# A change to a kernel

A Trainium2 kernel in raw Bass. Each change is traced through the code before it is run; then its result is given, and at the end why.

## The inputs

From the reference program:

~~~python
D_MODEL = 1024
BATCH = 1
SEQ = 256
DEPTH = 2
MIX_WIDTH = D_MODEL // 2
N_BRANCH = 3
A_HEAD_DIM = 64
A_HEADS = MIX_WIDTH // A_HEAD_DIM
A_WIDTH = A_HEADS * A_HEAD_DIM
A_RANK_W = 64
A_RANK_A = 64
A_RANK_G = 128
A_GN_EPS = 64e-5
B_KEY_DIM = 128
B_VAL_DIM = 128
B_HEADS = MIX_WIDTH // B_VAL_DIM
B_WIDTH = B_HEADS * B_VAL_DIM
B_CHUNK = 64
C_HEAD_DIM = 64
C_HEADS = MIX_WIDTH // C_HEAD_DIM
C_KV_HEADS = 2
C_WIDTH = C_HEADS * C_HEAD_DIM
IDX_HEADS = 4
IDX_DIM = C_HEAD_DIM
TOPK_MAX = 256
Q_BLOCK = 128
ROPE_THETA = 10000.0
D_FF = 2816
CONV_WIDTH = 3
NORM_EPS = 1e-6
A_COLS = 3 * A_WIDTH + A_RANK_W + A_RANK_A + A_RANK_G
B_COLS = 4 * B_WIDTH
C_COLS = C_WIDTH + 2 * C_KV_HEADS * C_HEAD_DIM + IDX_HEADS * IDX_DIM + IDX_DIM + IDX_HEADS
GATE_COLS = N_BRANCH * D_MODEL
IN_COLS = A_COLS + B_COLS + C_COLS + GATE_COLS
F32 = jnp.float32
FOX_HEADS = 8
FOX_HEAD_DIM = 64
MLA_HEADS = 8
MLA_Q_RANK = 256
MLA_KV_RANK = 128
MLA_NOPE_DIM = 64
MLA_ROPE_DIM = 32
def setup_inputs(seed=0):
    out = dict(first_inputs(seed))
    for name, value in second_inputs(seed + 1).items():
        if name != "x":
            out[name + "_2"] = value
    return out
def setup_inputs(seed=0):
    import zlib
    import numpy as np
    out = dict(_drawn_inputs(seed))
    spreads = {}
    factors = {'a_gn_g': 3.747,
     'a_gn_b': 3.289,
     'b_gn_g': 3.392,
     'b_gate_2': 2.734,
     'mla_q_norm_2': 4.513}
    for name, (base, spread) in spreads.items():
        noise = np.random.default_rng([zlib.crc32(name.encode()), seed]).standard_normal(out[name].shape)
        drawn = base * np.exp(spread * noise) if base else spread * noise
        out[name] = jnp.asarray(drawn.astype(out[name].dtype))
    for name, factor in factors.items():
        out[name] = (out[name] * factor).astype(out[name].dtype)
    return out
~~~

## The kernel

This version passes the check below. Parts that the changes do not touch are left out, as marked.

~~~python
from contextlib import ExitStack
import numpy as np
import concourse.bass as bass
from concourse import mybir
F32 = mybir.dt.float32
I32 = mybir.dt.int32
ALU = mybir.AluOpType
ACT = mybir.ActivationFunctionType
AX_X = mybir.AxisListType.X
P = 128
T = 256
NBLK = T // P
D = 1024
KT = D // P
DEPTH = 2
D_FF = 2816
MIX = 512
MT_ = MIX // P
HEADS = 8
HD = 64
# ... lines 21 to 24 left out
LEVELS = (1, 2, 4, 8, 16, 32, 64)
# ... lines 26 to 29 left out
GN_EPS = 64e-5
KAPPA = float(np.exp(-0.5))
W_SCALE = 256.0
# ... lines 33 to 35 left out
PART_X = 1.0 / (W_SCALE * X_SCALE)
# ... lines 37 to 49 left out
    at, out = 0, {}
# ... lines 51 to 62 left out
FFN_JOBS = [PAIR] * 22 + [ROWS] * 11
# ... lines 64 to 68 left out
GATES_AT1 = 21
# ... lines 70 to 109 left out
    def __init__(self, nc):
        self.nc, self.by_name, self.stack = nc, {}, ExitStack()
# ... lines 112 to 120 left out
def linker(eng, sig, own):
    count = {}
    def say(ins, name):
        count[name] = count.get(name, 0) + 1
        ins.then_inc(sig(name), 1)
        eng.wait_ge(sig(name), count[name])
    def link(ins):
        say(ins, own)
    def need(name, n=1):
        eng.wait_ge(sig(name), n)
    return link, say, need
class Memory:
    def __init__(self, nc, ctx):
        def sb(name, shape, dt=F32):
            return ctx.enter_context(nc.sbuf_tensor(name, shape, dt))
        self.ring = sb("weight_ring", [P, RING, SLOT])
        self.w_high = sb("weights_high", [P, RING, SLOT], F16)
        self.w_low = sb("weights_low", [P, RING, SLOT], F16)
        self.proj = sb("projected", [P, P_TILES, T])
        self.scratch = sb("scratch", [P, 64 * 256])
        self.h = sb("residual", [P, KT, T])
        self.u_high = sb("normed_high", [P, KT, T], F16)
        self.u_low = sb("normed_low", [P, KT, T], F16)
        self.y = sb("branch_out", [P, 3 * MT_, T])
        self.par = sb("parameters", [P, N_PAR])
        self.small_w = sb("small_weights", [P, 2560])
        self.const = sb("constants", [P, N_CONST])
        self.mla_cos = sb("mla_cos", [P, T])
        self.mla_sin = sb("mla_sin", [P, T])
        self.ps = ctx.enter_context(nc.psum_tensor("banks", [P, 8, 512], F32))
        self.gates = self.scratch[:, 40 * 256:64 * 256].rearrange("p (a t) -> p a t", t=T)
        self.beside_gates = self.scratch[:, 0:40 * 256]
    def c(self, name, width=P):
        return self.const[:, CC[name]:CC[name] + width]
class Cutter:
    def __init__(self, buffer):
        self.buffer, self.at = buffer, 0
# ... lines 158 to 167 left out
class Stream:
    def __init__(self, mem, dram, jobs, full):
        self.mem, self.dram, self.jobs, self.full = mem, dram, jobs, full
# ... lines 171 to 185 left out
    def high(self, act, nc, sig, g, used):
# ... lines 187 to 189 left out
        nc.scalar.activation(self.part(self.mem.w_high, g), self.part(self.mem.ring, g), ACT.Copy,
                             scale=W_SCALE).then_inc(sig("highs"), 1)
# ... lines 192 to 199 left out
        at = slice(k * n + c0, k * n + c0 + m)
# ... lines 201 to 206 left out
def split(nc, act, dve, sig, x, high, low, scale, name, n):
    if act is not None:
        nc.scalar.activation(high, x, ACT.Copy, scale=scale).then_inc(sig(name + "_high"), 1)
# ... lines 210 to 213 left out
def flat(ap):
    return ap.rearrange("p a t -> p (a t)")
class Norm:
    def __init__(self, mem, cut, gain):
        self.mem, self.gain = mem, gain
        self.sq, self.rstd, self.u = cut(KT, T), cut(T), cut(KT, T)
    def squares(self, nc, link, say, need):
        V, h, sq = nc.vector, self.mem.h, self.sq
        link(V.tensor_tensor(sq[:, 0:4, :], h[:, 0:4, :], h[:, 0:4, :], ALU.mult))
        need("upper_squares", 1)
        link(V.tensor_tensor(sq[:, 0:4, :], sq[:, 0:4, :], sq[:, 4:8, :], ALU.add))
        link(V.tensor_tensor(sq[:, 0:2, :], sq[:, 0:2, :], sq[:, 2:4, :], ALU.add))
        say(V.tensor_tensor(sq[:, 0, :], sq[:, 0, :], sq[:, 1, :], ALU.add), "squares")
# ... lines 227 to 229 left out
    def sum(self, pe, sig):
        pe.wait_ge(sig("squares"), 1)
# ... lines 232 to 237 left out
    def root(self, act, nc, sig, say):
        act.wait_ge(sig("mean_square"), 1)
        say(nc.scalar.activation(self.rstd, self.rstd, ACT.Sqrt), "root")
    def scale(self, dve, nc, sig, link, say, out=None):
        dve.wait_ge(sig("root"), 1)
        link(nc.vector.reciprocal(self.rstd, self.rstd))
        dst = self.u if out is None else out
        for k in range(KT):
            gain = self.mem.par[:, self.gain + k:self.gain + k + 1]
            say(nc.vector.scalar_tensor_tensor(out=dst[:, k, :], in0=self.mem.h[:, k, :],
                                               scalar=gain, in1=self.rstd, op0=ALU.mult,
                                               op1=ALU.mult), "normed")
            if out is None and k:
                self.pair(nc, sig, k - 1, dve=dve)
        if out is None:
            self.pair(nc, sig, KT - 1, dve=dve)
    def pair(self, nc, sig, k, act=None, dve=None):
        mem = self.mem
        split(nc, act, dve, sig, self.u[:, k, :], mem.u_high[:, k, :], mem.u_low[:, k, :],
              X_SCALE, "u", k + 1)
    def highs(self, act, nc, sig):
        for k in range(KT):
            act.wait_ge(sig("normed"), k + 1)
            self.pair(nc, sig, k, act=act)
def project_stage(nc, mem, sig, stream, layer, groups, first, gain, loads, beside):
    norm = Norm(mem, Cutter(mem.scratch), gain)
# ... lines 264 to 269 left out
    with nc.Block() as block:
# ... lines 271 to 296 left out
        def _(act):
# ... lines 298 to 306 left out
            for i, grp in enumerate(groups):
# ... lines 308 to 312 left out
                ins.then_inc(sig("bank_free"), 1)
# ... lines 314 to 322 left out
            def need(name, n=1):
                pe.wait_ge(sig(name), n)
# ... lines 325 to 347 left out
class Gates:
    def __init__(self, mem, stream, layer, first, a, b, banks, plan, first_banks=()):
        self.mem, self.stream, self.layer = mem, stream, layer
        self.jobs = list(range(a, b))
        tiles, self.first = 2 * len(self.jobs), first
        self.banks = (first_banks + banks * tiles)[:tiles]
        assert sum(plan) == 2 * len(self.jobs)
        self.slots = [range(sum(plan[:k]), sum(plan[:k + 1])) for k in range(len(plan))]
# ... lines 356 to 359 left out
    def high(self, act, nc, sig, n):
# ... lines 361 to 363 left out
        nc.scalar.activation(raw, raw, ACT.Copy, scale=W_SCALE).then_inc(sig("scaled"), 1)
# ... lines 365 to 375 left out
    def tensor(self, pe, sig, slot):
        mem = self.mem
        for i in self.slots[slot] if slot < len(self.slots) else ():
            n = i // 2
            if i % 2 == 0:
                pe.wait_ge(sig("lows"), n + 1)
            before = [t for t in range(i) if self.banks[t] == self.banks[i]]
            if before:
                pe.wait_ge(sig("gates_out"), before[-1] + 1)
            for k in range(KT):
                mm = product(pe, self.bank(i),
                             self.stream.weight(self.first + self.jobs[n], k, i % 2 * P, P),
                             mem.u_high[:, k, :], mem.u_low[:, k, :], k == 0, k == KT - 1)
            mm.then_inc(sig("gate_done"), 1)
    def out(self, act, nc, sig, i):
        act.wait_ge(sig("gate_done"), i + 1)
        nc.scalar.activation(self.mem.gates[:, 2 * self.jobs[0] + i, :], self.bank(i), ACT.Copy,
                             scale=PART_X).then_inc(sig("gates_out"), 1)
# ... lines 394 to 396 left out
    def scalar(self, act, nc, sig, slot):
        for i in self.slots[slot] if slot < len(self.slots) else ():
            if i:
                self.out(act, nc, sig, i - 1)
            if i % 2 == 0 and i // 2 + 2 < len(self.jobs):
                self.high(act, nc, sig, i // 2 + 2)
    def end(self, act, nc, sig):
        self.out(act, nc, sig, 2 * len(self.jobs) - 1)
def merge_stage(nc, mem, sig, stream, layer, first, bias):
    y_pair = mem.proj[:, 0:3 * MT_, :].bitcast(F16)
    m_pair = mem.proj[:, 3 * MT_:3 * MT_ + KT, :].bitcast(F16)
    cut = Cutter(mem.beside_gates)
# ... lines 409 to 414 left out
    def open_gates(act, br):
        gates = mem.gates[:, KT * br:KT * (br + 1), :]
# ... lines 417 to 423 left out
        ins.then_inc(sig("gates_open"), 1)
# ... lines 425 to 514 left out
def ffn_stage(nc, mem, sig, stream, layer, first, gain, conv, factor, loads=()):
    cut = Cutter(mem.scratch)
    norm = Norm(mem, cut, gain)
    RB = 3
# ... lines 519 to 529 left out
    with nc.Block() as block:
# ... lines 531 to 539 left out
        def _(act):
# ... lines 541 to 547 left out
            for j in range(PAIRS):
# ... lines 549 to 551 left out
                if conv:
# ... lines 553 to 558 left out
                    ins.then_inc(sig("tap_now"), 1)
# ... lines 560 to 563 left out
                else:
                    say(nc.scalar.activation(sg[:, j % RB, :], half(j, 0), ACT.Sigmoid,
                                             scale=PART_X), "gate_sigmoid")
# ... lines 567 to 573 left out
        def _(dve):
# ... lines 575 to 586 left out
            for j in range(PAIRS):
                if conv:
                    need("tap_now", j + 1)
                    for lag in (1, 2):
                        for n in range(2):
                            col = (2 - lag) * 44 + j + 22 * n
                            ins = nc.vector.scalar_tensor_tensor(
# ... lines 594 to 602 left out
                    s, gate, val = sg[:, j % RB, :], c[:, j % RB, 0, :], c[:, j % RB, 1, :]
# ... lines 604 to 651 left out
def final_norm_stage(nc, mem, sig, gain, store=None):
    norm = Norm(mem, Cutter(mem.scratch), gain)
    with nc.Block() as block:
# ... lines 655 to 668 left out
        if store is not None:
            @block.sync
            def _(sp):
                sp.wait_ge(sig("normed"), KT)
# ... lines 673 to 675 left out
class Solver:
    def __init__(self, mem, mt, t, tt, x, c):
        self.mem, self.mt, self.t, self.tt, self.x, self.c = mem, mt, t, tt, x, c
    def pool(self, pool, nc, sig, n):
        mem, LV = self.mem, len(LEVELS)
        pool.wait_ge(sig("mt_ready"), n + 1)
        for lv in range(LV):
            c = self.x if lv == 0 else self.c
            if lv > 1:
                pool.wait_ge(sig("c_used"), n * LV + lv)
            mask = mem.c("levels", LV * P)[:, lv * P:(lv + 1) * P]
            for g in range(2):
                hs = slice(4 * g, 4 * g + 4)
# ... lines 689 to 695 stand in the diff
            mm = pe.transpose(mem.ps[:, h // 4, (h % 4) * P:(h % 4 + 1) * P], self.x[:, h, :],
                              mem.c("ident"))
        mm.then_inc(sig("c_used"), 1)
        pe.wait_ge(sig("masked"), n + 1)
        for lv in range(1, LV):
            pe.wait_ge(sig("c_ready"), 2 * (n * LV + lv + 1))
            for g in range(2):
                pe.wait_ge(sig("t_ready"), 2 * (n * (LV) + lv - 1) + g + 1)
# ... lines 704 to 707 left out
            for g in range(2):
                pe.wait_ge(sig("x_ready"), 2 * (n * (LV - 1) + lv - 1) + g + 1)
                for h in range(4 * g, 4 * g + 4):
                    at = slice((h % 4) * P, (h % 4 + 1) * P)
                    mm = pe.matmul(mem.ps[:, 2 + g, at], self.x[:, h, :], self.tt[:, h, :],
                                   start=True, stop=True)
                    if lv < LV - 1:
# ... lines 715 to 721 stand in the diff
                if g == 0:
                    act.wait_ge(sig("x_summed"), n * (LV - 1) + lv)
                else:
# ... lines 725 to 731 stand in the diff
            return buffer[:, 4 * g:4 * g + 4, :]
        def bank(b):
            return mem.ps[:, b, :].rearrange("p (h t) -> p h t", h=4)
        dve.wait_ge(sig("c_used"), n * LV + 1)
        for g in range(2):
            link(nc.vector.tensor_tensor(four(self.t, g), bank(g), eye, ALU.add))
            say(nc.vector.tensor_tensor(four(self.tt, g), four(self.x, g), eye, ALU.add), "t_ready")
        for lv in range(1, LV):
            for g in range(2):
                dve.wait_ge(sig("growth_summed"), 2 * (n * (LV - 1) + lv - 1) + g + 1)
                if lv < LV - 1:
                    link(nc.vector.tensor_tensor(four(self.t, g), four(self.t, g), bank(4 + g),
# ... lines 744 to 749 stand in the diff
        cut = Cutter(mem.scratch)
        self.z = z = [cut(MT_, T) for _ in range(8)]
        self.ar = cut(MT_, 4, 2, HD)
# ... lines 753 to 758 stand in the diff
        self.mixed = cut.buffer[:, 0:14 * T].rearrange("p (a t) -> p a t", a=14)
        self.vector = {9: [self.shift_low_rank], 10: [self.shift], 11: [self.keys_squared],
                       13: [self.decays_summed], 14: [self.decays_centred],
                       15: [self.keys_guarded, self.keys_mixed], 16: [self.bonus_products],
                       17: [self.keys_unit], 18: [self.bonus_values, self.operands_near],
                       19: [self.operands_far], 20: [self.operands_state], "end": []}
        self.scalar = {8: [self.low_rank_in], 10: [self.gates_of_a], 13: [self.exps],
                       14: [self.keys_root], "end": []}
        self.tensor = {9: [self.low_rank_up], 11: [self.keys_sum], 15: [self.bonus_sum], "end": []}
    def two(self, b):
        return self.mem.ps[:, b:b + 2, :].rearrange("p a (b t) -> p (a b) t", t=T)
    def col(self, name, i):
        return self.mem.par[:, C1[name] + i:C1[name] + i + 1]
# ... lines 772 to 775 left out
        V, mixed, a_all = self.nc.vector, self.mixed, self.mem.proj[:, 0:14, :]
# ... lines 777 to 780 left out
    def shift(self, link, say, need, tiles=tuple(range(12))):
# ... lines 782 to 787 left out
        V, z = self.nc.vector, self.z
# ... lines 789 to 795 left out
        V, z = self.nc.vector, self.z
# ... lines 797 to 801 left out
        V, z = self.nc.vector, self.z
# ... lines 803 to 806 left out
    def decays_centred(self, link, say, need):
        V, z, mids, b1 = self.nc.vector, self.z, self.mids, slice(P, T)
# ... lines 809 to 818 left out
        V, z, one_ka = self.nc.vector, self.z, self.one_ka
# ... lines 820 to 827 left out
        V = self.nc.vector
# ... lines 829 to 834 left out
        say(self.nc.vector.tensor_tensor(self.bonus, self.two(4), self.p_v, ALU.mult), "bonus")
    def operands_near(self, link, say, need):
        V, z, ar, q64 = self.nc.vector, self.z, self.ar, self.q64
        need("exps", 7)
        link(V.scalar_tensor_tensor(out=ar.rearrange("p a q r t -> p (a q) r t")[:, :, 0, :],
                                    in0=q64(z[2]), scalar=-1.0, in1=q64(z[6]),
                                    op0=ALU.mult, op1=ALU.mult))
# ... lines 842 to 846 left out
        V = self.nc.vector
# ... lines 848 to 852 left out
    def operands_state(self, link, say, need):
        V, z, p_r, p_k = self.nc.vector, self.z, self.p_r, self.p_k
        b0, b1 = slice(0, P), slice(P, T)
# ... lines 856 to 858 left out
        link(V.scalar_tensor_tensor(out=p_k[:, :, b1], in0=z[2][:, :, b1], scalar=-1.0,
                                    in1=z[4][:, :, b1], op0=ALU.mult, op1=ALU.mult))
    def low_rank_in(self, link, say, need):
        need("shifted", 2)
        A, wa, gd = self.nc.scalar.activation, self.wa, self.gd
        link(A(wa[0:HD, :], wa[0:HD, :], ACT.Tanh))
        say(A(gd, gd, ACT.Sigmoid), "low_rank_ready")
    def gates_of_a(self, link, say, need):
        need("shifted", 14)
        need("up_summed", 3)
        A = self.nc.scalar.activation
# ... lines 870 to 879 left out
    def exps(self, link, say, need):
        A, z, b0, b1 = self.nc.scalar.activation, self.z, slice(0, P), slice(P, T)
        need("sums_centred", 1)
        say(A(flat(z[6]), flat(z[6]), ACT.Exp, scale=-KAPPA), "exps")
        say(A(flat(z[7]), flat(z[5]), ACT.Exp, scale=-KAPPA), "exps")
        say(A(flat(z[5]), flat(z[5]), ACT.Exp, scale=KAPPA), "exps")
# ... lines 886 to 902 left out
    def head_sums(self, pe, b, src, name):
        for i in range(2):
            mm = pe.matmul(self.mem.ps[:, b + i, :], self.mem.c("bones"),
                           flat(src[:, 2 * i:2 * i + 2, :]), start=True, stop=True)
        mm.then_inc(self.sig(name), 1)
    def keys_sum(self, pe, need):
        need("decay_sigmoid", 4)
        need("kk_squares", 1)
        self.head_sums(pe, 2, self.bt, "kk_sum")
    def bonus_sum(self, pe, need):
        need("a_sigmoid", 4)
        need("rk", 4)
        self.head_sums(pe, 4, self.kt, "bonus_sum")
def rwkv_stage(nc, mem, sig, rwkv, gates):
    z, ar, bt, kt, btp, ktp = rwkv.z, rwkv.ar, rwkv.bt, rwkv.kt, rwkv.btp, rwkv.ktp
# ... lines 918 to 929 stand in the diff
        @block.sync
        def _(sp):
            gates.sync(sp, sig)
        @block.vector
# ... lines 934 to 939 stand in the diff
            say(V.tensor_copy(kh_t, ps[:, 7, :]), "by_token")
            for n in range(NBLK):
                for kind, (seen_a, seen_r) in enumerate(((mt, qb), (ak, qk))):
                    for i, j in enumerate(BANK_ORDER):
                        need("pairs_summed", n * 8 + kind * 4 + i + 1)
                        src = ps[:, 4 * kind + j, :].rearrange("p (h q r t) -> p h q r t", h=2, q=2, r=2)
                        for r, (dst, mask) in enumerate(((seen_a, "strict"), (seen_r, "incl"))):
                            m = mem.c(mask).rearrange("p (q t) -> p q t", q=2).unsqueeze(1)
                            ins = V.tensor_tensor(
                                dst[:, 2 * j:2 * j + 2, :].rearrange("p h (q t) -> p h q t", q=2),
                                src[:, :, :, r, :], m.to_broadcast([P, 2, 2, HD]), ALU.mult)
                            if (kind, j, r) == (1, 3, 1):
                                say(ins, "masked")
                            elif (kind, j, r) == (0, 3, 0):
# ... lines 954 to 996 stand in the diff
            for n in range(NBLK):
                solver.pool(pool, nc, sig, n)
            gates.lows(pool, nc, sig)
        @block.tensor
        def _(pe):
            def need(name, n=1):
                pe.wait_ge(sig(name), n)
            for i in range(MT_):
                for n in range(NBLK):
                    pe.transpose(ps[:, 4 + n, i * P:(i + 1) * P], p_v[:, i, n * P:(n + 1) * P],
                                 mem.c("ident"))
# ... lines 1008 to 1011 left out
            def of_head(by_token, s, n=0):
                at = n * MIX + (2 * (s % 4) + s // 4) * HD
                return by_token[:, at:at + HD]
            def v_t(n, s):
                return of_head(flat(p_v), s, n)
            for n in range(NBLK):
                if n:
                    need("state", 1)
                for kind, (near, far) in enumerate(((bt, btp), (kt, ktp))):
                    for h in HEAD_ORDER:
                        o = ps[:, 4 * kind + h // 2, (h % 2) * T:(h % 2 + 1) * T]
                        for q, left in enumerate((near, far)):
                            mm = pe.matmul(o[:, q * P:(q + 1) * P],
                                           left[hp(h), h % 4, n * P:(n + 1) * P],
                                           ar[hp(h), h % 4, 2 * n + q, :, :].rearrange("p r t -> p (r t)"),
# ... lines 1027 to 1033 stand in the diff
                    if n:
                        mm = pe.matmul(o, p_k[hp(h), h % 4, b1], state[hp(h), h % 4, :],
                                       start=False, stop=True)
                mm.then_inc(sig("rhs_summed"), 1)
                need("rhs", n + 1)
                need("t_ready", 2 * len(LEVELS) * (n + 1))
                for h in range(HEADS):
                    mm = pe.matmul(ps[:, 4, h * HD:(h + 1) * HD], tt[:, h, :],
                                   rhs[:, h * HD:(h + 1) * HD], start=True, stop=True)
# ... lines 1043 to 1053 stand in the diff
                    for h in range(HEADS):
                        o = ps[hp(h), 1, (h % 4) * HD:(h % 4 + 1) * HD]
                        pe.matmul(o, of_head(bh_t, h), sa[:, h * HD:(h + 1) * HD],
                                  start=True, stop=False)
                        mm = pe.matmul(o, of_head(kh_t, h), v_t(n, h),
# ... lines 1059 to 1070 stand in the diff
    cut = Cutter(mem.beside_gates)
    key, cs, acc, vt = (cut(NH, T) for _ in range(4))
    diff = [cut(NH, T) for _ in range(2)]
    fac = [cut(NH, T) for _ in range(2)]
# ... lines 1075 to 1077 left out
    ps, par = mem.ps, mem.par
# ... lines 1079 to 1082 left out
    def flat(ap):
        return ap.rearrange("p a t -> p (a t)")
# ... lines 1085 to 1088 left out
    def two(b):
        return ps[:, b:b + 2, :].rearrange("p a (b t) -> p (a b) t", t=T)
    with nc.Block() as block:
        @block.vector
        def _(dve):
# ... lines 1094 to 1116 left out
            for h in range(NH):
                ins = V.tensor_scalar(key[:, h, :], key[:, h, :], lb_inv[:, h:h + 1], None, ALU.mult)
# ... lines 1119 to 1128 left out
            def gather(n):
# ... lines 1130 to 1132 left out
                else:
                    src = ps[:, 4 + 2 * (n % 2):6 + 2 * (n % 2), :].rearrange("p a (b t) -> p (a b) t", t=P)
                    if n <= len(LEVELS):
                        lv = len(LEVELS) - n
# ... lines 1137 to 1177 left out
        def _(act):
            link, say, need = linker(act, sig, "act_ops")
            A = nc.scalar.activation
# ... lines 1181 to 1207 left out
            def need(name, n=1):
                pe.wait_ge(sig(name), n)
# ... lines 1210 to 1252 left out
class Attention:
    def __init__(self, mem, cut, q, k, v, scale, bias, gates, first_slot=0):
        self.gates, self.first_slot = gates, first_slot
        self.mem, self.q, self.k, self.v, self.scale, self.bias = mem, q, k, v, scale, bias
        self.prob = [cut(T) for _ in range(3)]
        self.turned = [cut(T) for _ in range(3)]
        self.low, self.sums = cut(16), cut(16)
        self.units = [(h, n) for n in range(NBLK) for h in range(HEADS)]
    def vector(self, dve, nc, sig, link, say):
        V = nc.vector
        for i in range(len(self.units) + 1):
            if i < len(self.units):
                w = P * (self.units[i][1] + 1)
                dve.wait_ge(sig("scores"), i + 1)
                link(V.tensor_reduce(self.low[:, i:i + 1], self.mem.ps[:, i % 2, 0:w], AX_X, ALU.max))
                say(V.tensor_scalar(self.low[:, i:i + 1], self.low[:, i:i + 1], -self.scale, None,
                                    ALU.mult), "row_max")
            if i:
                j = i - 1
                w = P * (self.units[j][1] + 1)
                dve.wait_ge(sig("prob"), j + 1)
                link(V.reciprocal(self.sums[:, j:j + 1], self.sums[:, j:j + 1]))
                say(V.tensor_scalar(self.prob[j % 3][:, 0:w], self.prob[j % 3][:, 0:w],
                                    self.sums[:, j:j + 1], None, ALU.mult), "prob_scaled")
    def scalar(self, act, nc, sig, say):
        for i in range(len(self.units) + 2):
            if i < len(self.units):
                w = P * (self.units[i][1] + 1)
                act.wait_ge(sig("row_max"), i + 1)
                if i >= 3:
                    act.wait_ge(sig("prob_turned"), i - 2)
                say(nc.scalar.activation(self.prob[i % 3][:, 0:w], self.mem.ps[:, i % 2, 0:w], ACT.Exp,
                                         bias=self.low[:, i:i + 1], scale=self.scale,
                                         accum_out=self.sums[:, i:i + 1]), "prob")
            if i >= 2:
                j = i - 2
                w = P * (self.units[j][1] + 1)
                act.wait_ge(sig("prob_turned"), j + 1)
                if j >= 3:
                    act.wait_ge(sig("attended"), j - 2)
                say(nc.scalar.copy(self.turned[j % 3][:, 0:w], self.mem.ps[:, 3 + j % 2, 0:w]),
                    "turned_out")
            self.gates.scalar(act, nc, sig, self.first_slot + i)
        self.gates.end(act, nc, sig)
    def tensor(self, pe, sig):
        mem, n_units = self.mem, len(self.units)
        for i in range(n_units + 4):
            if i < n_units:
# ... lines 1301 to 1306 left out
                self.bias(pe, mem.ps[:, i % 2, :], h, n).then_inc(sig("scores"), 1)
# ... lines 1308 to 1343 left out
    cut = Cutter(mem.beside_gates)
    score = [cut(T) for _ in range(NBLK)]
    bias = [cut(T) for _ in range(NBLK)]
    part, wi, top, vt = cut(T), cut(NBLK, 4), cut(8), cut(NBLK, P)
    ps = mem.ps
# ... lines 1349 to 1371 left out
            say(V.tensor_copy(vt, ps[:, 5, 0:T].rearrange("p (n d) -> p n d", n=NBLK)), "values")
# ... lines 1373 to 1408 left out
            def need(name, n=1):
                pe.wait_ge(sig(name), n)
# ... lines 1411 to 1433 left out
def mla_angles_stage(nc, mem, sig, pos):
    cut = Cutter(mem.scratch)
# ... lines 1436 to 1441 left out
    with nc.Block() as block:
        @block.sync
        def _(sp):
            sp.dma_start(where.bitcast(I32), pos.to_broadcast([P, T])).then_inc(sig("positions"), 16)
# ... lines 1446 to 1474 left out
    at = len(FFN_JOBS)
# ... lines 1476 to 1482 left out
def fox_stage(nc, mem, sig, gates):
    cut = Cutter(mem.beside_gates)
    vt, logf, size, c8 = cut(NBLK, MIX), cut(T), cut(T), cut(T)
    ps, par = mem.ps, mem.par
    f = mem.proj[0:HEADS, X_F, :]
    logf, size, c8 = (b[0:HEADS, :] for b in (logf, size, c8))
    bias = par[0:HEADS, C2["fox_b"]:C2["fox_b"] + 1]
# ... lines 1490 to 1501 left out
    with nc.Block() as block:
# ... lines 1503 to 1510 left out
            say(V.tensor_copy(vt, ps[:, 0:2, :]), "values")
# ... lines 1512 to 1534 left out
        def _(pe):
# ... lines 1536 to 1540 left out
            pe.wait_ge(sig("values"), 1)
# ... lines 1542 to 1546 left out
    cut = Cutter(mem.beside_gates)
    qf, kf, vt = cut(HEADS, T), cut(HEADS, T), cut(NBLK, MIX)
    sq, rstd = cut(3, T), cut(2, T)
    ps, par = mem.ps, mem.par
# ... lines 1551 to 1567 left out
            say(V.tensor_tensor(sq, c_all, c_all, ALU.mult), "squares")
# ... lines 1569 to 1590 left out
            say(V.tensor_copy(vt, ps[:, 1:3, :]), "values")
# ... lines 1592 to 1613 left out
            def need(name, n=1):
                pe.wait_ge(sig(name), n)
# ... lines 1616 to 1651 left out
        self.nc, self.mem, self.sig = nc, mem, sig
        cut = Cutter(mem.scratch)
# ... lines 1654 to 1656 left out
        self.vnew, self.rhs, self.state = cut(MIX), cut(MIX), cut(MT_, HD)
# ... lines 1658 to 1661 left out
        self.squares = self.z[3:5]
# ... lines 1663 to 1682 left out
    def two(self, b):
        return self.mem.ps[:, b:b + 2, :].rearrange("p a (b t) -> p (a b) t", t=T)
# ... lines 1685 to 1687 left out
        V, decay = self.nc.vector, self.decay
        need("bank_free", 2)
        link(V.tensor_scalar(decay, decay, self.par8("dt_bias"), None, ALU.add))
        say(V.scalar_tensor_tensor(out=self.size, in0=decay, scalar=-1.0, in1=decay,
                                   op0=ALU.mult, op1=ALU.max), "a_size")
    def gate_sums(self, link, say, need):
        V, size = self.nc.vector, self.size
        need("log_term", 1)
        link(V.scalar_tensor_tensor(out=size, in0=self.decay, scalar=0.0, in1=size, op0=ALU.max,
                                    op1=ALU.add))
# ... lines 1698 to 1703 left out
        V, x, conv, par = self.nc.vector, self.x, self.conv, self.mem.par
# ... lines 1705 to 1740 left out
        V = self.nc.vector
        link(V.reciprocal(flat(root), flat(root)))
        say(V.scalar_tensor_tensor(out=flat(x), in0=flat(x), scalar=factor, in1=flat(root),
                                   op0=ALU.mult, op1=ALU.mult), "unit")
    def columns(self, link, say, need):
        V, cols = self.nc.vector, self.cols
# ... lines 1747 to 1751 left out
        V, kq, b1 = self.nc.vector, self.kq, slice(P, T)
        need("beta_spread", 1)
        kq5 = kq.rearrange("p a n w t -> p (a n) w t")
        say(V.scalar_tensor_tensor(out=kq5[:, :, 0, :],
                                   in0=flat(self.k).rearrange("p (a t) -> p a t", t=P), scalar=-1.0,
                                   in1=self.mem.ps[:, 6:8, :].rearrange("p a (b t) -> p (a b) t", t=P),
                                   op0=ALU.mult, op1=ALU.mult), "beta_keys")
        link(V.tensor_copy(kq5[:, :, 1, :], flat(self.q).rearrange("p (a t) -> p a t", t=P)))
        spread = self.mem.ps[:, 2, :].rearrange("p (a t) -> p a t", a=MT_)
# ... lines 1761 to 1763 left out
        V = self.nc.vector
# ... lines 1765 to 1772 left out
        A, size = self.nc.scalar.activation, self.size
        need("a_size", 1)
        link(A(self.ea, self.par8("a_log"), ACT.Exp))
        link(A(size, size, ACT.Exp, scale=-1.0))
        say(A(size, size, ACT.Ln, bias=1.0), "log_term")
# ... lines 1778 to 1793 left out
    def head_sums(self, pe, b, src, name):
        for i in range(2):
            mm = pe.matmul(self.mem.ps[:, b + i, :], self.mem.c("bones"),
                           flat(src[:, 2 * i:2 * i + 2, :]), start=True, stop=True)
        mm.then_inc(self.sig(name), 1)
# ... lines 1799 to 1812 left out
        ps, mem = self.mem.ps, self.mem
# ... lines 1814 to 1840 left out
def delta_stage(nc, mem, sig, delta, gates):
    z, kq, vt, kt, qh, kh = delta.z, delta.kq, delta.vt, delta.kt, delta.qh, delta.kh
    vnew, rhs, state, cols, gsum = delta.vnew, delta.rhs, delta.state, delta.cols, delta.gsum
    k, dz, two, ps, par = delta.k, delta.dz, delta.two, mem.ps, mem.par
# ... lines 1845 to 1848 left out
    def hp(s):
        return slice(HD * (s // 4), HD * (s // 4) + HD)
    def head(s):
        return 2 * (s % 4) + s // 4
    with nc.Block() as block:
# ... lines 1854 to 1857 left out
        def _(dve):
            link, say, need = linker(dve, sig, "dve_ops")
            V = nc.vector
            for n in range(NBLK):
# ... lines 1862 to 1872 left out
                if n == 0:
                    kt4 = kt.rearrange("p (a b d) -> p b a d", a=4, b=2)
                    for b in range(2):
                        ins = V.tensor_tensor(kt4[:, b, :, :], kt4[:, b, :, :],
# ... lines 1877 to 1909 left out
        def _(act):
            link, say, need = linker(act, sig, "act_ops")
            A = nc.scalar.activation
            for n in range(NBLK):
# ... lines 1914 to 1916 left out
                for s in range(HEADS):
                    need("rows_spread", n * 2 + s // 4 + 1)
                    say(A(dec[:, s, :], ps[:, 2 + s // 4, (s % 4) * P:(s % 4 + 1) * P], ACT.Exp,
                          bias=cols[:, 0, n, head(s):head(s) + 1]), "decay")
# ... lines 1921 to 1935 left out
        def _(pe):
            def need(name, n=1):
                pe.wait_ge(sig(name), n)
            for n in range(NBLK):
# ... lines 1940 to 1978 left out
                if n == 0:
                    need("keys_to_end", 2)
                    for s in range(HEADS):
                        h = head(s)
                        mm = pe.matmul(ps[hp(s), 1, (s % 4) * HD:(s % 4 + 1) * HD],
# ... lines 1984 to 1988 left out
            delta.head_sums(pe, 2, z[0], "out_square_sums")
            gates.tensor(pe, sig, 1)
    sig.end()
# ... lines 1992 to 1998 stand in the diff
FOX_SLOTS = (1, 1, 0) * 4
MLA_SLOTS = (1, 1) + (1, 0) * 8
def hybrid_blocks(nc, w1, w2, par1, par2, small1, small2, xt, const, pos, out):
    with ExitStack() as ctx:
        mem = Memory(nc, ctx)
        full = [ctx.enter_context(nc.semaphore("slot_full_%d" % i)) for i in range(RING)]
# ... lines 2005 to 2007 left out
        def row(ap, layer):
            return ap[bass.ds(layer, 1)].rearrange("a p n -> (a p) n")
# ... lines 2010 to 2016 left out
        with nc.Fori(0, DEPTH) as layer:
            stream = Stream(mem, w1, JOBS1, full)
            loads = [lambda sp: sp.dma_start(mem.par[:, 0:N_PAR1], row(par1, layer)),
                     lambda sp: sp.dma_start(mem.small_w[:, 0:2 * MIX], row(small1, layer))]
            rwkv = Rwkv(nc, mem, sig)
# ... lines 2022 to 2028 stand in the diff
                      Gates(mem, stream, layer, GATES_AT1, 8, GATE_JOBS, (2, 7), DSA_SLOTS))
            merge_stage(nc, mem, sig, stream, layer, GATES_AT1 + GATE_JOBS, None)
            ffn_stage(nc, mem, sig, stream, layer, FFN_AT1, C1["ffn_g"],
# ... lines 2032 to 2035 left out
        with nc.Fori(0, DEPTH) as layer:
            stream = Stream(mem, w2, JOBS2, full)
            loads = [lambda sp: sp.dma_start(mem.par[:, 0:N_PAR2], row(par2, layer)),
                     lambda sp: sp.dma_start(mem.small_w[:], row(small2, layer))]
# ... lines 2040 to 2070 left out
def pack_block1(i):
    w1 = np.zeros((DEPTH, len(JOBS1), P, SLOT), np.float32)
    par = np.zeros((DEPTH, P, N_PAR1), np.float32)
    small = np.zeros((DEPTH, P, 2 * MIX), np.float32)
# ... lines 2075 to 2102 left out
def pack_block2(i):
    w2 = np.zeros((DEPTH, len(JOBS2), P, SLOT), np.float32)
    par = np.zeros((DEPTH, P, N_PAR2), np.float32)
    small = np.zeros((DEPTH, P, 2560), np.float32)
# ... lines 2107 to 2152 left out
~~~

## The check

Each version is built for the chip and then run in the instruction-level simulator with its race detector on. The run must end, and the outputs must be finite and agree with the reference within bounds. A version can fail by a data race, a semaphore race, a deadlock, NaN or inf, wrong values, a read of memory that it has not written, or a refusal by the build. The simulator fills memory that was never written with NaN and refuses most reads of bytes that still belong to an earlier tile.

## Change 1, to the kernel above

~~~diff
--- before.py
+++ after.py
@@ -689,7 +689,7 @@
                 ins = nc.gpsimd.tensor_tensor(c[:, hs, :], self.mt[:, hs, :],
                                               mask.unsqueeze(1).to_broadcast([P, 4, P]), ALU.mult)
                 ins.then_inc(sig("c_ready"), 1)
-    def tensor(self, pe, sig, n):
+    def tensor(self, pe, sig, n, beside={}):
         mem, LV = self.mem, len(LEVELS)
         pe.wait_ge(sig("c_ready"), 2 * (n * LV + 1))
         for h in range(HEADS):
@@ -715,7 +715,9 @@
                         mm = pe.matmul(mem.ps[:, 4 + g, at], self.tt[:, h, :], self.x[:, h, :],
                                        start=True, stop=True)
                 mm.then_inc(sig("growth_summed"), 1)
-    def scalar(self, act, nc, sig, n):
+            for step in beside.get(lv, ()):
+                step(pe)
+    def scalar(self, act, nc, sig, n, beside={}):
         mem, LV = self.mem, len(LEVELS)
         for lv in range(1, LV):
             for g in range(2):
@@ -725,7 +727,9 @@
                     act.wait_ge(sig("c_used"), n * LV + lv + 1)
                 nc.scalar.copy(self.x[:, 4 * g:4 * g + 4, :].rearrange("p h t -> p (h t)"),
                                mem.ps[:, g, :]).then_inc(sig("x_ready"), 1)
-    def vector(self, dve, nc, sig, n, link, say):
+            for step in beside.get(lv, ()):
+                step()
+    def vector(self, dve, nc, sig, n, link, say, beside={}):
         mem, LV = self.mem, len(LEVELS)
         eye = mem.c("ident").unsqueeze(1).to_broadcast([P, 4, P])
         def four(buffer, g):
@@ -744,6 +748,42 @@
                                                  ALU.add))
                 say(nc.vector.tensor_tensor(four(self.tt, g), four(self.tt, g), bank(2 + g),
                                             ALU.add), "t_ready")
+            for step in beside.get(lv, ()):
+                step()
+class TokenNorm:
+    def __init__(self, mem, sig, wide, square, stat, heads, width, eps):
+        self.mem, self.sig, self.wide, self.square = mem, sig, wide, square
+        self.heads, self.width, self.eps = heads, width, eps
+        self.total, self.spread = stat[:, 0:heads], stat[:, heads:2 * heads]
+    def by_head(self, ap):
+        return ap.rearrange("p (h d) -> p h d", d=self.width)
+    def all_of_head(self, small):
+        return small.unsqueeze(2).to_broadcast([P, self.heads, self.width])
+    def centre(self, nc, link):
+        V, x = nc.vector, self.by_head(self.wide)
+        link(V.tensor_reduce(self.total, x, AX_X, ALU.add))
+        link(V.tensor_scalar(self.total, self.total, -1.0 / self.width, None, ALU.mult))
+        link(V.tensor_tensor(x, x, self.all_of_head(self.total), ALU.add))
+    def squares(self, nc, link, say):
+        V = nc.vector
+        link(V.tensor_tensor(self.square, self.wide, self.wide, ALU.mult))
+        link(V.tensor_reduce(self.spread, self.by_head(self.square), AX_X, ALU.add))
+        say(V.tensor_scalar(self.spread, self.spread, 1.0 / self.width, self.eps, ALU.mult, ALU.add),
+            "variance")
+    def root(self, act, nc, say, n):
+        act.wait_ge(self.sig("variance"), n)
+        say(nc.scalar.activation(self.spread, self.spread, ACT.Sqrt), "std")
+    def scale(self, nc, link, say, need, n):
+        V, x = nc.vector, self.by_head(self.wide)
+        need("std", n)
+        link(V.reciprocal(self.spread, self.spread))
+        say(V.tensor_tensor(x, x, self.all_of_head(self.spread), ALU.mult), "normed")
+    def turn(self, pe, n, bank):
+        pe.wait_ge(self.sig("normed"), n)
+        for i in range(MT_):
+            mm = pe.transpose(self.mem.ps[:, bank, i * P:(i + 1) * P],
+                              self.wide[:, i * P:(i + 1) * P], self.mem.c("ident"))
+        mm.then_inc(self.sig("normed_turned"), 1)
 class Rwkv:
     def __init__(self, nc, mem, sig):
         self.nc, self.mem, self.sig = nc, mem, sig
@@ -753,6 +793,7 @@
         self.bt, self.kt, self.btp, self.ktp = (cut(MT_, T) for _ in range(4))
         self.rhs, self.sa, self.state, self.kh_t = cut(MIX), cut(MIX), cut(MT_, HD), cut(MIX)
         self.jump, self.one_ka, self.mids = cut(MT_, 2), cut(MT_), cut(MT_, 4)
+        self.stat = cut(2 * HEADS)
         self.p_r, self.p_k, self.p_v = (mem.proj[:, i:i + 4, :] for i in (A_R, A_K, A_V))
         self.wa, self.gd = mem.proj[:, A_WA, :], mem.proj[:, A_G, :]
         self.bonus, self.gate, self.out = mem.y[:, 4:8, :], mem.y[:, 8:12, :], mem.y[:, 0:4, :]
@@ -918,12 +959,14 @@
     rhs, sa, state, kh_t = rwkv.rhs, rwkv.sa, rwkv.state, rwkv.kh_t
     p_r, p_k, p_v = rwkv.p_r, rwkv.p_k, rwkv.p_v
     bonus, gate, out = rwkv.bonus, rwkv.gate, rwkv.out
-    ps, two, col, head_sums = mem.ps, rwkv.two, rwkv.col, rwkv.head_sums
+    ps, two, col = mem.ps, rwkv.two, rwkv.col
     b0, b1 = slice(0, P), slice(P, T)
     bh_t = mem.proj[:, A_WA:A_WA + 2, :].rearrange("p a t -> p (a t)")
     mt, t_, tt, x, c, qb, ak, qk = (
         zi.rearrange("p a t -> p (a t)").rearrange("p (h t) -> p h t", h=HEADS) for zi in z)
     solver = Solver(mem, mt, t_, tt, x, c)
+    norm = TokenNorm(mem, sig, rhs, kh_t, rwkv.stat, HEADS, HD, GN_EPS)
+    TURN_BANK = (7, 6)
     def hp(s):
         return slice(HD * (s // 4), HD * (s // 4) + HD)
     with nc.Block() as block:
@@ -934,6 +977,25 @@
         def _(dve):
             link, say, need = linker(dve, sig, "dve_ops")
             V = nc.vector
+            def leave(n):
+                need("normed_turned", n + 1)
+                need("bonus_shifted", MT_)
+                for i in range(MT_):
+                    at = slice(n * P, (n + 1) * P)
+                    ins = V.scalar_tensor_tensor(out=out[:, i, at],
+                                                 in0=ps[:, TURN_BANK[n], i * P:(i + 1) * P],
+                                                 scalar=col("gn_g", i), in1=bonus[:, i, at],
+                                                 op0=ALU.mult, op1=ALU.add)
+                    if i == MT_ - 1:
+                        say(ins, "turned_read")
+                    else:
+                        link(ins)
+                link(V.tensor_tensor(out[:, :, at], out[:, :, at], gate[:, :, at], ALU.mult))
+            def tail(n):
+                return {1: [lambda: norm.centre(nc, link)],
+                        2: [lambda: norm.squares(nc, link, say)],
+                        4: [lambda: norm.scale(nc, link, say, need, n + 1)],
+                        5: [lambda: leave(n)]}
             need("turned", 1)
             say(V.tensor_copy(p_v, two(4)), "by_token")
             say(V.tensor_copy(bh_t, ps[:, 6, :]), "by_token")
@@ -954,43 +1016,33 @@
                                 say(ins, "mt_ready")
                             else:
                                 link(ins)
-                solver.vector(dve, nc, sig, n, link, say)
+                solver.vector(dve, nc, sig, n, link, say, tail(0) if n else {})
                 need("rhs_summed", n + 1)
                 say(V.tensor_copy(rhs.rearrange("p (b a) -> p b a", b=2), ps[:, 6:8, 0:T]), "rhs")
                 need("sa_summed", n + 1)
                 say(V.tensor_copy(sa, ps[:, 4, :]), "sa")
                 need("y_summed", n + 1)
-                say(V.tensor_copy(out[:, :, n * P:n * P + P],
-                                  ps[:, 0, :].rearrange("p (a t) -> p a t", a=MT_)), "y_out")
+                say(V.tensor_copy(rhs.rearrange("p (a b d) -> p b a d", a=4, b=2),
+                                  ps[:, 4:6, 0:T].rearrange("p b (a d) -> p b a d", a=4)), "y_out")
                 if n == 0:
                     need("state_summed", 1)
                     say(V.tensor_copy(flat(state), ps[:, 1, 0:MT_ * HD]), "state")
-            need("mean_sum", 1)
-            link(V.scalar_tensor_tensor(out=z[0], in0=two(2), scalar=-1.0 / HD, in1=out,
-                                        op0=ALU.mult, op1=ALU.add))
-            say(V.tensor_tensor(flat(z[1]), flat(z[0]), flat(z[0]), ALU.mult), "deviations")
-            need("var_sum", 1)
-            say(V.tensor_scalar(z[1], two(4), 1.0 / HD, GN_EPS, ALU.mult, ALU.add), "variance")
-            need("std", 1)
-            link(V.reciprocal(flat(z[1]), flat(z[1])))
-            link(V.tensor_tensor(flat(z[0]), flat(z[0]), flat(z[1]), ALU.mult))
-            for i in range(MT_):
-                link(V.tensor_scalar(z[0][:, i, :], z[0][:, i, :], col("gn_g", i), col("gn_b", i),
-                                     ALU.mult, ALU.add))
-            link(V.tensor_tensor(z[0], z[0], bonus, ALU.add))
-            link(V.tensor_tensor(out, z[0], gate, ALU.mult))
+            for steps in tail(1).values():
+                for step in steps:
+                    step()
         @block.scalar
         def _(act):
             link, say, need = linker(act, sig, "act_ops")
             A = nc.scalar.activation
             gates.begin(act, nc, sig)
-            for n in range(NBLK):
-                solver.scalar(act, nc, sig, n)
+            for i in range(MT_):
+                say(A(bonus[:, i, :], bonus[:, i, :], ACT.Identity, bias=col("gn_b", i)),
+                    "bonus_shifted")
+            solver.scalar(act, nc, sig, 0)
+            solver.scalar(act, nc, sig, 1, {2: [lambda: norm.root(act, nc, say, 1)]})
+            norm.root(act, nc, say, 2)
             gates.scalar(act, nc, sig, 0)
             gates.scalar(act, nc, sig, 1)
-            need("variance", 1)
-            say(A(flat(z[1]), flat(z[1]), ACT.Sqrt), "std")
-            gates.scalar(act, nc, sig, 2)
             gates.end(act, nc, sig)
         @block.gpsimd
         def _(pool):
@@ -1027,7 +1079,10 @@
                                            start=True, stop=True)
                         if h % 2:
                             mm.then_inc(sig("pairs_summed"), 1)
-                solver.tensor(pe, sig, n)
+                solver.tensor(pe, sig, n, {5: [lambda pe: norm.turn(pe, 1, TURN_BANK[0])]} if n
+                              else {})
+                if n:
+                    need("turned_read", 1)
                 for h in range(HEADS):
                     o = ps[:, 6 + h // 4, (h % 4) * HD:(h % 4 + 1) * HD]
                     mm = pe.matmul(o, ak[:, h, :], v_t(n, h), start=True, stop=(n == 0))
@@ -1043,11 +1098,11 @@
                 mm.then_inc(sig("sa_summed"), 1)
                 need("sa", n + 1)
                 for h in range(HEADS):
-                    o = ps[hp(h), 0, (h % 4) * P:(h % 4 + 1) * P]
-                    pe.matmul(o, sa[:, h * HD:(h + 1) * HD], qb[:, h, :], start=True, stop=False)
-                    mm = pe.matmul(o, v_t(n, h), qk[:, h, :], start=False, stop=(n == 0))
+                    o = ps[:, 4 + h // 4, (h % 4) * HD:(h % 4 + 1) * HD]
+                    pe.matmul(o, qb[:, h, :], sa[:, h * HD:(h + 1) * HD], start=True, stop=False)
+                    mm = pe.matmul(o, qk[:, h, :], v_t(n, h), start=False, stop=(n == 0))
                     if n:
-                        mm = pe.matmul(o, state[hp(h), h % 4, :], p_r[hp(h), h % 4, b1],
+                        mm = pe.matmul(o, p_r[hp(h), h % 4, b1], state[hp(h), h % 4, :],
                                        start=False, stop=True)
                 mm.then_inc(sig("y_summed"), 1)
                 if n == 0:
@@ -1059,12 +1114,8 @@
                                        start=False, stop=True)
                     mm.then_inc(sig("state_summed"), 1)
             gates.tensor(pe, sig, 0)
-            need("y_out", 2)
-            head_sums(pe, 2, out, "mean_sum")
+            norm.turn(pe, 2, TURN_BANK[1])
             gates.tensor(pe, sig, 1)
-            need("deviations", 1)
-            head_sums(pe, 4, z[1], "var_sum")
-            gates.tensor(pe, sig, 2)
     sig.end()
 def hgrn_stage(nc, mem, sig, gates):
     NH = MIX // P
@@ -1992,7 +2043,7 @@
 def in_groups():
     groups = tile_groups([(i // 2, (i % 2) * P, P, 0, i) for i in range(C_WI)])
     return groups + [[(C_WI // 2, 0, 4, 0, C_WI)]]
-RWKV_SLOTS = (1, 1, 4)
+RWKV_SLOTS = (4, 2)
 HGRN_SLOTS = (2,) + (1, 1, 0) * 2 + (1, 0, 0, 2, 1)
 DSA_SLOTS = (4,) + (1, 0, 0) * 4
 DELTA_SLOTS = (1, 5)
@@ -2022,7 +2073,7 @@
             project_stage(nc, mem, sig, stream, layer, in_groups(), 0, C1["mix_g"], loads,
                           rwkv)
             rwkv_stage(nc, mem, sig, rwkv,
-                       Gates(mem, stream, layer, GATES_AT1, 0, 3, (1, 6, 7), RWKV_SLOTS))
+                       Gates(mem, stream, layer, GATES_AT1, 0, 3, (1, 2, 3), RWKV_SLOTS))
             hgrn_stage(nc, mem, sig,
                        Gates(mem, stream, layer, GATES_AT1, 3, 8, (2, 3), HGRN_SLOTS))
             dsa_stage(nc, mem, sig,
~~~

### Trace

1. The diff, hunk by hunk.
   - `Solver.tensor`, `scalar` and `vector` gain `beside`, run once per `lv` after the `g` loop.
   - New `TokenNorm`: `wide`, `square`, `stat`; semaphores `variance`, `std`, `normed`, `normed_turned`.
   - `Rwkv.stat = cut(16)`.
   - `rwkv_stage`: `norm` uses `rhs` as wide and `kh_t` as square; `TURN_BANK = (7, 6)`.
   - DVE: `leave`, `tail`; y copied from banks 4 and 5 into `rhs`; old tail removed.
   - ACT: `bonus` shifted by `gn_b`, `root` inside solver 1 and after it.
   - PE: turn at lv 5 of block 1, `turned_read` wait, y with swapped operands in banks 4 and 5, final turn in bank 6.
   - `RWKV_SLOTS` is (4, 2); gate banks become (1, 2, 3).

2. Space. `scratch` holds 64*256 = 16384 floats per partition. z 8*1024 = 8192; `ar` 4*4*2*64 = 2048, total 10240; bt, kt, btp, ktp 4096, total 14336; rhs 512, sa 512, state 256, kh_t 512, total 16128; jump 8, one_ka 4, mids 16, total 16156; stat 16, total 16172. That leaves 212 floats. `mem.gates` starts at float 10240, so it aliases these buffers. Jobs 0 to 2 write tiles 0 to 5, floats 10240 to 11775, which is bt and half of kt. rhs, kh_t and stat lie beyond. `out` writes only after `gate_done`, from PE matmuls issued after every pair matmul that reads bt and kt; the Trainium skill's tensor engine page states matmuls complete in program order. The overlap is ordered.

3. Is y computed right with the operands exchanged? Old: lhsT `sa` [j, d], rhs `qb` [j, t], giving [d, t]. New: lhsT `qb[:, h, :]`, rhs `sa`, giving [t, d] on 128 partitions. The state term takes `p_r[hp(h), ...]` [k, t] against `state` [k, v], both on the same partitions. Slot h goes to bank 4 + h//4, columns (h%4)*64. The copy `"p b (a d) -> p b a d"` into `"p (a b d) -> p b a d"` puts a = s%4, b = s//4 at channel a*128 + b*64 + d, matching `head = 2*(s % 4) + s // 4`. Transposing columns i*128 onward then yields channel tile i. Layout agrees.

4. Accumulation flags. For each h the group runs start, add, and for n = 1 another add, before the next h begins in that bank. A `start` clears the bank's bits, but earlier groups are finished by then. No partial sum is lost.

5. Banks 4 and 5 before y: `sa` in bank 4 is read by DVE, and PE has `need("sa", n + 1)`. Bank 5 is read by `bank(4 + g)` adds before the last `t_ready`; PE waits `2 * len(LEVELS) * (n + 1)` = 14, then 28. Each block says t_ready 2 + 6*2 = 14, so the counts match. After y of block 0, pairs of block 1 overwrite banks 4 and 5: PE has `need("state", 1)`, and DVE says `state` after `y_out`. Closed.

6. `rhs` reused for y. At block 0, DVE waits `y_summed`, which PE reaches after `sa_summed`, so the rhs reads are done. State matmuls use `sa`, v, `bh_t`, `kh_t`, not rhs. In block 1 DVE rewrites `rhs` after `leave(0)`, which held `need("normed_turned", 1)`; PE's transposes have read it. `kh_t` is squared into during block 1; PE reads it only in the block-0 state sum, and DVE waited `state_summed` 1.

7. Could the interleaved block 1 lock up? At lv 1 DVE centres; at lv 2 it says `variance` 1. ACT at lv 2 copies x (needed by PE for growth lv 2) and only then waits `variance` 1, so DVE can finish lv 2. ACT says `std` 1. DVE at lv 4 needs `std` 1, already independent of later work. PE at lv 5 issues growth, increments `growth_summed`, then waits `normed` 1, said at DVE lv 4. DVE at lv 5 uses that growth, then waits `normed_turned` 1. Pool waits only on `mt_ready` and `c_used`. PE lines 704 to 707 are left out, but no step printed makes PE wait on the lv 5 tail before the turn. After lv 6 PE waits `turned_read` 1, said in `leave(0)` on i = 3. No cycle is visible.

8. Bank 7 for turn 1: last read by DVE's mask operations of block 1. PE passed `pe.wait_ge(sig("masked"), n + 1)` = 2 before lv 1. rhs matmuls then write banks 6 and 7 only after `turned_read`. Bank 6 for turn 2: its rhs values were copied before `rhs` 2, which PE waited for. Both are ordered.

9. Gate banks now (1, 2, 3), tiles 1,2,3,1,2,3. Bank 1 was last read by ACT's x copy at lv 6, whose `x_ready` PE waits before growth. Banks 2 and 3 were last read by the tt adds, under `t_ready` 28. Tile 3 waits `gates_out` 1, tile 4 waits 2, tile 5 waits 3. ACT slot 0 runs i = 0..3: out(0), out(1), out(2), with `high(2)` at i = 0; slot 1 does out(3), out(4); `end` does out(5). The plan sums to 6. PE tile 3 waits ACT, which first waits `variance` 2 in `root`; DVE gives that after `y_summed` 2, issued by PE before the gates. The final turn waits `normed` 2, fed by the same root. The bodies of `begin` and `lows` are left out; jobs 0 and 1 are evidently raised before slot 0, since `scalar` starts at job 2.

10. Removed waits: `mean_sum`, `var_sum`, `deviations`, and PE's `y_out` 2. Their consumers went too. `head_sums` loses its local name, and no printed line of the stage uses it after.

11. `bonus` is rewritten in place by ACT with `ACT.Identity` and a [P, 1] bias, and DVE has `need("bonus_shifted", MT_)` before reading. `leave` has one PSUM input, one SBUF input and a per-partition scalar, which is legal. The result (norm*g + b + bonus)*gate equals the old formula. `total` and `spread` are written by reductions before any read; `at` remains bound after its loop. `tail(1).values()` runs 1, 2, 4, 5 in insertion order.

12. Semaphore counts: `variance`, `normed` and `turned_read` come from DVE only, `std` from ACT, `normed_turned` from PE. Each second increment depends on a chain past the first wait. No ambiguous wait appears.

13. Weighing: no fault is found. The riskiest access is the turn into bank 7 inside the block-1 solver, closed by the `masked` wait before it and `need("turned_read", 1)` after it. The forecast is a pass, with the left-out gate and solver lines as the remaining uncertainty.

Verdict before the run: it passes the check (chance of passing: 87 in 100).

### Result

The version passed the check.

## Why change 1 passed

A near version failed with a data race:

~~~text
PsumBankConflict: PSUM bank conflict (core 0): PE WRITE(banks) and the earlier PE WRITE(banks) both use PSUM bank 0, partitions 0-31, and nothing orders them: the earlier instruction is PE instruction #1457 and engine PE is only synchronized with PE instructions through #1445. PSUM collision: two Tensor Engine matmuls from different row tiles (stationary operands at SBUF partitions 0 and 64, tiling mode 64x128) write the same PSUM bank quadrant (partitions 0-127 and 0-127) without ordering. The PE array runs different row tiles of one tiling mode concurrently; on trn2 this is NRT error 1004 (PSUM_COLLISION) at 4 or more fp32 columns per matmul and silently wrong sums at 1-2 columns.
[cut]
~~~

From that version to this one:

~~~diff
--- before.py
+++ after.py
@@ -1023,5 +1023,6 @@
                 say(V.tensor_copy(sa, ps[:, 4, :]), "sa")
                 need("y_summed", n + 1)
-                say(V.tensor_copy(rhs, ps[:, 0, :]), "y_out")
+                say(V.tensor_copy(rhs.rearrange("p (a b d) -> p b a d", a=4, b=2),
+                                  ps[:, 4:6, 0:T].rearrange("p b (a d) -> p b a d", a=4)), "y_out")
                 if n == 0:
                     need("state_summed", 1)
@@ -1098,5 +1099,5 @@
                 need("sa", n + 1)
                 for h in range(HEADS):
-                    o = of_head(ps[:, 0, :], h)
+                    o = ps[:, 4 + h // 4, (h % 4) * HD:(h % 4 + 1) * HD]
                     pe.matmul(o, qb[:, h, :], sa[:, h * HD:(h + 1) * HD], start=True, stop=False)
                     mm = pe.matmul(o, qk[:, h, :], v_t(n, h), start=False, stop=(n == 0))
@@ -2073,5 +2074,5 @@
                           rwkv)
             rwkv_stage(nc, mem, sig, rwkv,
-                       Gates(mem, stream, layer, GATES_AT1, 0, 3, (2, 3, 5), RWKV_SLOTS))
+                       Gates(mem, stream, layer, GATES_AT1, 0, 3, (1, 2, 3), RWKV_SLOTS))
             hgrn_stage(nc, mem, sig,
                        Gates(mem, stream, layer, GATES_AT1, 3, 8, (2, 3), HGRN_SLOTS))
~~~

The rule is on the PSUM skill page and agrees with the message: TensorE writes from different row tiles must not be in one bank × quadrant at once. The swapped state term `pe.matmul(o, p_r[hp(h), h % 4, b1], state[hp(h), h % 4, :], ...)` has K = 64, at partitions 0 for heads 0 to 3 and 64 for heads 4 to 7, and now writes all 128 output partitions.

What keeps it right is `o = ps[:, 4 + h // 4, (h % 4) * HD:(h % 4 + 1) * HD]`: one bank per row tile, 4 and 5. The `rhs` sums use `6 + h // 4` in the same way. Before the change the old operand order wrote `ps[hp(h), 0, ...]`, so the two row tiles shared bank 0 but not its quadrants.

The near version had `of_head(ps[:, 0, :], h)`, all heads in bank 0, and the message names bank 0, partitions 0 and 64, mode 64x128. The pair is likely the state terms of heads 3 and 4: if #1445 is the last instruction before y, #1457 is the twelfth, head 3's third matmul.

The copy into `rhs` follows the banks. Gate banks had to leave 5, since nothing makes PE wait for `y_out` 2 before `gates.tensor(pe, sig, 0)`; keeping (2, 3, 5) with the new y was not run.

On a chip. No chip run of this version is shown, and a pass in the simulator leaves that open.

The trace in hindsight. The forecast was right. The decisive fact was within reach but untested: step 3 saw `p_r` and `state` on the same partitions and slot h in bank 4 + h//4, and step 4 checked only accumulation flags. Neither asked whether row tiles at partitions 0 and 64 share a bank, the one fault the near run shows. Step 13 named the turn into bank 7 instead. Steps 5 and 9 hold on recount: 14 and 28 for `t_ready`, and `gates_out` 1, 2, 3. Step 7 rested on left-out solver lines, and step 9 guessed at `begin`; the pass leaves no deadlock or race there in the simulator.

To carry over. When a matmul's operands are swapped so that its output spans all partitions, check whether stationary operands of K = 64 at partitions 0 and 64 now write one PSUM bank; give each row tile its own bank, and recheck who else uses the new banks.
